# Three-layer hybrid of recurrent, convolutional and attention mixers with feed-forward blocks

A Trainium2 kernel in Tile, and a series of changes to it. Each change is traced through the code, then its result is given.

The residual stream stays in SBUF as eight feature-major tiles `self.h[d]` of 128 features by 512 tokens. `project` splits each fp32 weight tile, and finds each activation already split, into a high and a low float32r part, and adds three products per contraction block into one PSUM bank; `project_tokens` does the same with tokens on the partitions. `first_mix` joins gated linear attention, a short convolution and sliding-window attention, and each of two `second_mix` layers joins attention over 128 selected keys (`dsa`) with an HGRN recurrence, a feed-forward block following each. ScalarE makes the high parts and activations, VectorE and GpSimd do the elementwise work, TensorE multiplies and transposes, and the SP queue loads weights. Tiles come from tagged slots, and the order between engines follows from the tracked reads and writes of each tile.

## The inputs

The reference program's inputs, by name, type and shape:

~~~text
x: float32 [1, 512, 1024]
g_mix: float32 [1, 1024]
w_in: float32 [1, 1024, 7440]
gla_w_alpha: float32 [1, 16, 512]
gla_b_alpha: float32 [1, 512]
gla_norm_g: float32 [1, 512]
conv_w: float32 [1, 3, 512]
swa_sinks: float32 [1, 8]
w_gla_o: float32 [1, 512, 1024]
w_conv_o: float32 [1, 512, 1024]
w_swa_o: float32 [1, 512, 1024]
w_o: float32 [1, 1024, 1024]
g_ffn: float32 [1, 1024]
w_up: float32 [1, 1024, 5632]
ffn_conv_w: float32 [1, 3, 5632]
w_down: float32 [1, 2816, 1024]
g_final: float32 [1024]
positions_2: int32 [1, 512]
w_in_2: float32 [2, 1024, 5956]
w_proj_attn_2: float32 [2, 512, 1024]
w_proj_hgrn_2: float32 [2, 512, 1024]
w_out_2: float32 [2, 1024, 1024]
norm_mix_2: float32 [2, 1024]
norm_ffn_2: float32 [2, 1024]
q_norm_2: float32 [2, 64]
k_norm_2: float32 [2, 64]
hgrn_norm_2: float32 [2, 128]
hgrn_lower_bound_2: float32 [2, 512]
w_ffn_in_2: float32 [2, 1024, 5632]
w_ffn_out_2: float32 [2, 2816, 1024]
~~~

## The kernel

This version passes the check below. Parts that the changes do not touch are left out, as marked.

~~~python
import math
from contextlib import ExitStack, contextmanager
import numpy as np
import concourse.bass as bass
import concourse.tile as tile
from concourse import mybir
from concourse._compat import with_exitstack
F32 = mybir.dt.float32
F32R = mybir.dt.float32r
I32 = mybir.dt.int32
U8 = mybir.dt.uint8
AF = mybir.ActivationFunctionType
OP = mybir.AluOpType
AX = mybir.AxisListType
P = 128
T = 512
NT = 4
KD = 8
KF = 22
WARM = 12
ORDER = "xhX123kKqvQabcd"
EPS = 1e-6
NEG = -1e30
UNSEEN = -2e38
TAKEN = -3e38
VEC = {}
_n = 0
for _name, _w in (("g_mix", 8), ("g_ffn", 8), ("g_final", 8), ("norm_mix0", 8), ("norm_mix1", 8),
                  ("norm_ffn0", 8), ("norm_ffn1", 8), ("b_alpha", 4), ("gla_g", 4), ("conv_w", 12),
                  ("ffn_conv", 132), ("hgrn_norm", 2), ("lb0", 4), ("lb1", 4)):
    VEC[_name] = (_n, _n + _w)
    _n += _w
NVEC = _n
CST = {}
# ... lines 35 to 38 left out
NCST = _n
LEVELS = (1, 2, 4, 8, 16, 32)
def constants():
    c = np.zeros((P, NCST), np.float32)
    def put(name, a):
        c[:, CST[name][0]:CST[name][1]] = a
# ... lines 45 to 54 left out
    for h in LEVELS:
        n = np.repeat(np.arange(64 // h), h)[None, :]
        m.append((i // (2 * h) == n) & (i % (2 * h) < h))
    return c, np.concatenate(m, axis=1).astype(np.float32)
class Builder:
    def __init__(self, ctx, tc, A):
# ... lines 61 to 63 left out
        pool = lambda name, **kw: ctx.enter_context(tc.tile_pool(name=name, **kw))
# ... lines 65 to 75 left out
    def t(self, name, dtype=F32, shape=None):
        return self.bp.tile(shape or [P, T], dtype, name=name, tag="t", bufs=self.SLOTS["t"])
    SLOTS = {"t": 32, "i": 8, "g": 5, "h": 7, "a": 7}
    BANKS = {"h": 2, "a": 2}
    @contextmanager
    def on(self, lane):
        old, self.lane = self.lane, lane
        yield
        self.lane = old
    def mixing(self):
        self.lows = [self.nc.gpsimd, self.nc.gpsimd, self.nc.vector]
    def feeding(self):
        self.lows = [self.nc.vector]
    def i(self, name, dtype=F32, shape=None):
        return self.bp.tile(shape or [P, T], dtype, name=name, tag="i", bufs=self.SLOTS["i"])
    def g(self, name, dtype=F32, shape=None):
        return self.bp.tile(shape or [P, T], dtype, name=name, tag="g", bufs=self.SLOTS["g"])
    def u(self, name, dtype=F32, shape=None):
        return self.bp.tile(shape or [P, T], dtype, name=name, tag="u" + self.lane, bufs=self.SLOTS[self.lane])
    def small(self, name, n, bufs=3, dtype=F32):
        return self.sp.tile([P, n], dtype, name=name, tag=f"s{n}_{name}", bufs=bufs)
    def mm(self, shape=None):
        return self.pp.tile(shape or [P, T], F32, name="mm", tag="mm", bufs=4)
    def at(self, shape=None):
        return self.pp.tile(shape or [P, T], F32, name="at", tag="p" + self.lane, bufs=self.BANKS[self.lane])
    def vec(self, name, i=0):
        a = VEC[name][0] + i
        return self.vecs[:, a:a + 1]
    def cst(self, name):
        a, b = CST[name]
        return self.csts[:, a:b]
    def weights(self, src, n, w=P, pieces=False):
        nc = self.nc
        ws = []
        step = 512 // w if w < 512 // 2 else 1
        with self.tc.high_priority():
            raw = self.wp.tile([P, 1024], F32, name="wraw", tag="wraw", bufs=3)[:, 0:n * w].rearrange(
                "p (n w) -> p n w", n=n)
            if pieces:
                for k in range(n):
                    nc.sync.dma_start(raw[:, k, :], src[:, k, :])
            else:
                nc.sync.dma_start(raw, src)
            for k in range(0, n, step):
                m = min(step, n - k)
                wh, wl = [self.wp.tile([P, 512], F32R, name=a, tag=a, bufs=3)[:, 0:m * w].rearrange(
                    "p (m w) -> p m w", m=m) for a in ("whi", "wlo")]
                nc.scalar.copy(wh, raw[:, k:k + m, :])
                eng = self.lows[self.count % len(self.lows)]
                self.count += 1
                eng.tensor_tensor(wl, raw[:, k:k + m, :], wh.bitcast(F32), op=OP.subtract)
                ws += [(wh[:, i, :], wl[:, i, :]) for i in range(m)]
        return ws
    def project_tokens(self, src, X, out):
# ... lines 130 to 132 left out
        for k in range(0, KD, 2):
# ... lines 134 to 136 left out
            ws = self.first.pop(0) if self.first else self.weights(src[k // 2], 2, w)
            for i, (wh, wl) in zip((k, k + 1), ws):
                for t in range(NT):
                    xh, xl = [x[:, t * P:(t + 1) * P] for x in X[i]]
                    nc.tensor.matmul(ps[t][:, 0:w], xh, wl, start=i == 0, stop=False)
                    nc.tensor.matmul(ps[t][:, 0:w], xl, wh, start=False, stop=False)
                    nc.tensor.matmul(ps[t][:, 0:w], xh, wh, start=False, stop=i == KD - 1)
                    if i == KD - 1:
                        with self.tc.high_priority():
                            out(t, ps[t][:, 0:w], self.rcol[:, t:t + 1])
    def token_copies(self, src, X, name):
        tiles = [self.t(name) for _ in range(NT)]
        def out(t, ps, r):
            self.nc.scalar.activation(tiles[t][:, 0:ps.shape[1]], ps, AF.Copy, scale=r)
        self.project_tokens(src, X, out)
        return tiles
    def project(self, src, X):
        nc = self.nc
        n = len(X)
        ps = self.mm()
        for k in range(0, n, 8):
            e = min(k + 8, n)
            ws = self.weights(src[:, k:e, :] if n > 8 else src, e - k)
            for i, (wh, wl) in zip(range(k, e), ws):
                xh, xl = X[i]
                nc.tensor.matmul(ps, wl, xh, start=i == 0, stop=False)
                nc.tensor.matmul(ps, wh, xl, start=False, stop=False)
                nc.tensor.matmul(ps, wh, xh, start=False, stop=i == n - 1)
        return ps
    def evict(self, out, ps, other=None, scale=None):
        with self.tc.high_priority():
            other = self.rstd if other is None else other
            if scale is None:
                self.nc.vector.tensor_tensor(out, ps, other, op=OP.mult)
            else:
                self.nc.vector.scalar_tensor_tensor(out, ps, scale, other, op0=OP.mult, op1=OP.mult)
        return out
    def split(self, x, name, pool=False, alloc=None):
        alloc = alloc or self.t
        hi = alloc(name + "h", F32R)
        lo = alloc(name + "l", F32R)
        self.nc.scalar.copy(hi, x)
        (self.nc.gpsimd if pool else self.nc.vector).tensor_sub(lo, x, hi.bitcast(F32))
        return hi, lo
    def split_into(self, y, x, c):
        hi, lo = y
        self.nc.scalar.copy(hi[:, c], x)
        self.nc.vector.tensor_tensor(lo[:, c], x, hi.bitcast(F32)[:, c], op=OP.subtract)
    def scaled(self, ps, name, alloc=None):
        o = (alloc or self.t)(name)
        self.evict(o, ps)
        return o
    def rsqrt(self, v, n, y=None):
        nc = self.nc
        y = self.small("rsq_y", n) if y is None else y
        w = self.small("rsq_w", n)
        nc.vector.tensor_scalar(y.bitcast(I32), v.bitcast(I32), -0.5, 1597463007.0, op0=OP.mult, op1=OP.add)
        for _ in range(3):
            nc.vector.tensor_tensor(w, v, y, op=OP.mult)
            nc.vector.scalar_tensor_tensor(w, w, -0.5, y, op0=OP.mult, op1=OP.mult)
            nc.vector.scalar_tensor_tensor(y, w, 1.5, y, op0=OP.add, op1=OP.mult)
        return y
    def transpose4(self, src, dst, idx=None):
        ps = self.at([P, NT, P])
        for t in range(NT):
            self.nc.tensor.transpose(ps[:, t, :], src[:, t * P:(t + 1) * P], self.ident)
        if dst is not None:
            self.nc.scalar.copy(dst, ps)
        return ps
    def sum_squares(self, a):
        ps = self.at([P, NT, 2])
        for t in range(NT):
            self.nc.tensor.matmul(ps[:, t, :], a[:, t * P:(t + 1) * P], self.ones[:, 0:2], start=True, stop=True)
        return ps[:, :, 0]
    def broadcast(self, col, name):
        nc = self.nc
        dg = self.u("diag", shape=[P, NT, P])
        for t in range(NT):
            nc.vector.tensor_scalar(dg[:, t, :], self.ident, col[:, t:t + 1], None, op0=OP.mult)
        ps = self.at()
        nc.tensor.matmul(ps, self.ones, dg.rearrange("p t q -> p (t q)"), start=True, stop=True)
        o = self.t(name) if name == "rstd1" else self.xp.tile([P, T], F32, name=name, tag="rstd", bufs=1)
        nc.scalar.copy(o, ps)
        return o
    def squares(self, h, acc, d):
        nc = self.nc
        if d < len(acc):
            nc.scalar.activation(acc[d], h, AF.Square)
            return None
        sq = self.u("sq")
        nc.scalar.activation(sq, h, AF.Square)
        if d < KD - 1:
            a = acc[d % len(acc)]
            (nc.vector if d % 2 and len(acc) > 1 else nc.gpsimd).tensor_tensor(a, a, sq, op=OP.add)
            return None
        for a in [sq] + acc[1:]:
            nc.vector.tensor_tensor(acc[0], acc[0], a, op=OP.add)
        return acc[0]
    def make_x(self, d, h, g):
        nc = self.nc
        hi = self.xp.tile([P, T], F32R, name="xh", tag="xh", bufs=KD)
        lo = self.xp.tile([P, T], F32R, name="xl", tag="xl", bufs=KD)
        nc.scalar.activation(hi, h, AF.Copy, scale=g)
        nc.vector.scalar_tensor_tensor(lo, h, g, hi.bitcast(F32), op0=OP.mult, op1=OP.subtract)
        return hi, lo
    def normed(self, gname, update, n=1, defer=False):
        nc = self.nc
        acc = [self.u("acc") for _ in range(n)]
        X = []
        for d in range(KD):
            update(d)
            X.append(self.make_x(d, self.h[d], self.vec(gname, d)))
            parts = self.squares(self.h[d], acc, d)
        def finish():
            ss = self.sum_squares(parts)
            v = self.small("var", NT)
            nc.vector.tensor_scalar(v, ss, 1.0 / 1024, EPS, op0=OP.mult, op1=OP.add)
            self.rcol = self.small("rcol", NT, bufs=1)
            self.rstd = self.broadcast(self.rsqrt(v, NT, self.rcol), "rstd")
# ... lines 256 to 260 left out
    def normed_twice(self, g1, g2, update):
        nc = self.nc
        acc, acc2 = [self.u("acc")], [self.u("acc2")]
        X = []
# ... lines 265 to 287 left out
    def settle(self):
        for d in range(KD):
            self.nc.vector.tensor_tensor(self.h[d], self.h[d], self.pending, op=OP.mult)
        self.pending = None
    def setup(self):
        nc, A, cp = self.nc, self.A, self.cp
        self.vecs = cp.tile([P, NVEC], F32, name="vecs")
        self.csts = cp.tile([P, NCST], F32, name="csts")
        self.ident = self.cst("ident")
        self.ones = cp.tile([P, P], F32, name="ones")
        self.h = [self.hp.tile([P, T], F32, name=f"h{d}") for d in range(KD)]
# ... lines 299 to 313 left out
    def late_setup(self):
        nc, A, cp = self.nc, self.A, self.cp
        self.masks = cp.tile([P, NT * 640], U8, name="masks")
# ... lines 317 to 323 left out
        self.pos = cp.tile([P, NT], I32, name="pos")
        nc.sync.dma_start(self.pos, A["pos"])
        self.half = cp.tile([P, 6], F32, name="half")
# ... lines 327 to 329 left out
        self.sink = cp.tile([P, 8], F32, name="sink")
        nc.sync.dma_start(self.sink, A["rows"][:, 512:520])
    def chunk(self, ap, n=NT):
        return ap.rearrange("p (n c) -> p n c", n=n)
    def recurrence(self, qi, kl, dec, v, AT, gate, gain, scale, name):
# ... lines 335 to 340 left out
        S = self.u("rS", shape=[P, NT - 1, P])
# ... lines 342 to 362 left out
    def gla_head(self, B, q, k, v, gate, gain, name):
        nc = self.nc
        s = 1.0 / 16
        AT = self.u("AT")
        nc.gpsimd.memset(AT, 0.0)
        n = 8
        D = self.u("gD")
        nc.vector.tensor_tensor(self.chunk(D, n), self.chunk(B, n),
                                self.chunk(B, n)[:, :, 31:32].to_broadcast([P, n, 64]), op=OP.subtract)
        E = self.u("gE")
# ... lines 373 to 380 left out
        X = self.u("lvx")
# ... lines 382 to 389 left out
        E = self.u("rE")
# ... lines 391 to 394 left out
        D = self.u("rD")
# ... lines 396 to 399 left out
    def across(self, X, AT):
        ps = self.at([P, NT, 64])
        for t in range(NT):
            self.nc.tensor.matmul(ps[0:64, t, :], X[:, t * P:t * P + 64], X[:, t * P + 64:(t + 1) * P],
                                  start=True, stop=True)
        self.nc.vector.tensor_copy(self.chunk(AT)[0:64, :, 64:P], ps[0:64])
    def hgrn_head(self, F, q, k, v, gate, gain, name):
        nc = self.nc
        AT = self.u("AT")
# ... lines 409 to 413 left out
        G = self.u("hG")
        for i, h in enumerate(LEVELS + (64,)):
            n = T // (2 * h)
            X = self.u("lvx")
# ... lines 418 to 420 left out
            if h == 1:
                XY = X[:, 0:256].rearrange("p (n r) -> p n r", n=n)
# ... lines 423 to 429 left out
            else:
                nc.vector.tensor_tensor(Xv[:, :, 1, :], Fv[:, :, 1, :], qv[:, :, 1, :], op=OP.mult)
                nc.gpsimd.tensor_tensor(Xv[:, :, 0, :], Gv[:, :, 0, :], kv[:, :, 0, :], op=OP.mult)
                nc.gpsimd.tensor_tensor(Gv[:, :, 0, :], Gv[:, :, 0, :],
                                        Fv[:, :, 1, h - 1:h].to_broadcast([P, n, h]), op=OP.mult)
            nc.vector.tensor_tensor(Fv[:, :, 1, :], Fv[:, :, 1, :],
# ... lines 436 to 444 left out
            for t in range(NT):
                rhs = X[:, t * P:(t + 1) * P].rearrange("p (n s r) -> p n s r", n=m, s=2)[:, :, 1, :]
                nc.tensor.matmul(ps[0:r, t, :].rearrange("p (n r) -> p n r", n=m), X[:, t * P:t * P + r], rhs,
                                 start=True, stop=True)
            nc.vector.copy_predicated(Av[0:r, :, 1, :], mk[0:r], ps[0:r].rearrange("p t (n r) -> p (t n) r", n=m))
        dec = self.small("dec", NT)
        nc.vector.tensor_copy(dec, self.chunk(F)[:, :, P - 1])
        nc.vector.tensor_tensor(F, F, q, op=OP.mult)
        nc.gpsimd.tensor_tensor(G, G, k, op=OP.mult)
        return self.recurrence(F, G, dec, v, AT, gate, gain, 0.25, name)
    def scan(self, x, name):
        o = self.i(name)
        for t in range(NT):
            c = slice(t * P, (t + 1) * P)
            self.nc.vector.tensor_tensor_scan(o[:, c], self.ones, x[:, c], 0.0, op0=OP.mult, op1=OP.add)
        return o
    def swa(self, proj, X):
        nc, A = self.nc, self.A
        self.late_setup()
        bias = [self.t("alibi", shape=[P, 2, 2 * P]) for _ in range(4)]
        for m in range(4):
            for s in range(2):
                nc.vector.tensor_scalar(bias[m][:, s, :], self.cst("dist"), 2.0 ** -(2 * m + s + 1), None, op0=OP.mult)
        nsink = self.cp.tile([P, 8], F32, name="nsink")
        sink = self.sink
        nc.vector.tensor_scalar(nsink, sink, -1.0, None, op0=OP.mult)
        skv = self.token_copies(A["w_skv"], X, "skv")
        sk = self.t("sk")
        ps = self.at()
        pg = self.at()
        for t in range(NT):
            c = slice(t * P, (t + 1) * P)
            nc.tensor.transpose(ps[:, c], skv[t][:, 0:P], self.ident)
            nc.tensor.transpose(pg[0:16, c], skv[t][:, 2 * P:2 * P + 16], self.ident)
        nc.scalar.copy(sk, ps)
        self.ga = self.t("ga")[0:16, :]
        nc.scalar.copy(self.ga, pg[0:16, :])
        self.log_alphas()
        sq = [self.evict(self.t("sq"), proj(), scale=0.125) for _ in range(4)]
        y = [(self.t("ysh", F32R), self.t("ysl", F32R)) for _ in range(4)]
        for n in range(NT):
            w = P if n == 0 else 2 * P
            nm = self.small("nm", 8)
            Ls = {}
            for m2 in (0, 2):
                ps = [self.at([P, 2, 2 * P]) for _ in range(2)]
                L = [self.u("sL", shape=[P, 2, 2 * P]) for _ in range(2)]
                for m in range(2):
                    for s in range(2):
                        r = slice(64 * s, 64 * s + 64)
                        nc.tensor.matmul(ps[s][:, m, 0:w], sq[m2 + m][r, n * P:(n + 1) * P],
                                         sk[r, (n + 1) * P - w:(n + 1) * P], start=True, stop=True)
                for m in range(2):
                    for s in range(2):
                        hd = m2 + m + 4 * s
                        Ls[hd] = L[s][:, m, 0:w]
                        nc.vector.tensor_tensor_reduce(Ls[hd], ps[s][:, m, 0:w], bias[hd // 2][:, hd % 2, 2 * P - w:],
                                                       -1.0, 3e38, op0=OP.add, op1=OP.min, accum_out=nm[:, hd:hd + 1])
                for s in range(2):
                    pr = slice(m2 + 4 * s, m2 + 4 * s + 2)
                    nc.vector.tensor_tensor(nm[:, pr], nm[:, pr], nsink[:, pr], op=OP.min)
            den = self.small("den", 8)
# ... lines 507 to 510 left out
            for h2 in (0, 4, 2, 6):
                pt = self.at([P, 2, 2, P])
                for s in range(2):
                    hd = h2 + s
                    nc.scalar.activation(Ls[hd], Ls[hd], AF.Exp, scale=-1.0,
                                         bias=nm[:, hd:hd + 1], accum_out=den[:, hd:hd + 1])
                    for kb in range(w // P):
                        nc.tensor.transpose(pt[:, s, kb, :], Ls[hd][:, kb * P:(kb + 1) * P], self.ident)
                PT = self.u("sPT", shape=[P, 2, 2, P])
                nc.scalar.copy(PT[:, :, 0:w // P, :], pt[:, :, 0:w // P, :])
                for s in range(2):
                    hd = h2 + s
                    for kb in range(w // P):
                        nc.tensor.matmul(o[:, hd, :], PT[:, s, kb, :],
                                         skv[n + 1 - w // P + kb][:, P + 64 * (hd // 4):P + 64 * (hd // 4) + 64],
                                         start=kb == 0, stop=kb == w // P - 1)
            nc.vector.tensor_tensor(den, den, es, op=OP.add)
            nc.vector.reciprocal(den, den)
            on = self.u("son", shape=[P, 8, 64])
            nc.vector.tensor_tensor(on, o, den[:, :, None].to_broadcast([P, 8, 64]), op=OP.mult)
            ps = self.transpose4(on.rearrange("p n c -> p (n c)"), None)
            for m in range(4):
                self.split_into(y[m], ps[:, m, :], slice(n * P, (n + 1) * P))
        return y
    def log_alphas(self):
        nc = self.nc
        walpha = self.t("walpha")[0:16, :]
        nc.sync.dma_start(walpha, self.A["walpha"])
        self.logs, sigs = [], []
        for hd in range(4):
            ps = self.at()
            nc.tensor.matmul(ps, walpha[:, hd * P:(hd + 1) * P], self.ga, start=True, stop=True)
            x = self.t("alpha")
            nc.vector.tensor_scalar(x, ps, self.vec("b_alpha", hd), None, op0=OP.add)
            self.logs.append(x)
        for x in self.logs:
            a = self.u("sig")
            nc.scalar.activation(a, x, AF.Abs)
            nc.scalar.activation(a, a, AF.Sigmoid)
            nc.gpsimd.tensor_scalar(x, x, 0.0, None, op0=OP.min)
            sigs.append(a)
        for x, a in zip(self.logs, sigs):
            nc.scalar.activation(a, a, AF.Ln)
            nc.vector.tensor_tensor(x, x, a, op=OP.add)
    def first_mix(self, X):
        nc, A = self.nc, self.A
        W = A["w_in"]
        it = iter(range(W.shape[0]))
        proj = lambda: self.project(W[next(it)], X)
        gv = self.token_copies(A["w_gv"], X, "gv")
        with self.on("a"):
            yswa = self.swa(proj, X)
        ygla = []
        for hd in range(4):
            B = self.scan(self.logs[hd], "B")
            k = self.scaled(proj(), "gk", self.i)
            q = self.evict(self.i("gq"), proj(), scale=128 ** -0.5)
            v = [a[:, hd * P:(hd + 1) * P] for a in gv]
            g = self.silu2(proj(), "gr")
            ygla.append(self.gla_head(B, q, k, v, g, self.half[:, hd:hd + 1], "yg"))
        yconv = []
        for c in range(4):
# ... lines 573 to 575 left out
            self.evict(cc, proj())
            nc.gpsimd.tensor_tensor(cc, cc, cx, op=OP.mult)
            y = self.conv(cc, [self.vec("conv_w", 4 * i + c) for i in range(3)], self.u("cy"))
            cb = self.u("cb")
# ... lines 580 to 585 left out
    def conv(self, x, w, y):
        nc = self.nc
        nc.scalar.activation(y, x, AF.Copy, scale=w[2])
        nc.vector.scalar_tensor_tensor(y[:, 1:], x[:, :T - 1], w[1], y[:, 1:], op0=OP.mult, op1=OP.add)
        nc.vector.scalar_tensor_tensor(y[:, 2:], x[:, :T - 2], w[0], y[:, 2:], op0=OP.mult, op1=OP.add)
        return y
    def silu2(self, ps, name):
        x = self.scaled(ps, name, self.i)
        t = self.u("tanh")
        self.nc.scalar.activation(t, x, AF.Tanh, scale=0.5)
        self.nc.vector.scalar_tensor_tensor(x, t, 1.0, x, op0=OP.add, op1=OP.mult)
        return x
    def gate(self, src, X):
        g = self.g("gate")
        self.evict(g, self.project(src, X))
        self.nc.scalar.activation(g, g, AF.Tanh, scale=0.5)
        return g
    def merge(self, W, X, WO, y, acc, ahead, last):
        nc = self.nc
        G = [self.gate(W[m], X) for m in range(ahead)]
# ... lines 606 to 621 left out
    def residual(self, src, X, scale=1.0):
        def update(d):
            ps = self.project(src[d], X)
            h = self.h[d]
            with self.tc.high_priority():
                if scale == 1.0:
                    self.nc.vector.tensor_tensor(h, h, ps, op=OP.add)
                else:
                    self.nc.vector.scalar_tensor_tensor(h, ps, scale, h, op0=OP.mult, op1=OP.add)
        return update
    def act(self, j, x):
        return self.split(x, "act", alloc=self.t if j < 16 else self.i if j < 20 else self.g)
# ... lines 634 to 647 left out
    def second_ffn(self, l, X):
        nc, W = self.nc, self.A["w_ffn_in"][l]
        acts = []
        for j in range(KF):
            g = self.u("fg")
            self.evict(g, self.project(W[2 * j], X))
            nc.scalar.activation(g, g, AF.Silu)
            nc.gpsimd.tensor_tensor(g, g, self.rstd, op=OP.mult)
            a = self.u("act")
            self.evict(a, self.project(W[2 * j + 1], X), g)
            acts.append(self.act(j, a))
        return acts
    def rope_tables(self):
        nc, cp = self.nc, self.cp
        posf = cp.tile([P, NT], F32, name="posf")
        nc.vector.tensor_copy(posf, self.pos)
        self.cos2 = cp.tile([P, NT, 64], F32, name="cos2")
        self.sin2 = cp.tile([P, NT, 64], F32, name="sin2")
# ... lines 666 to 693 left out
    def bounds(self):
# ... lines 695 to 697 left out
        c = lambda name: self.cp.tile([P, 4], F32, name=name)
# ... lines 699 to 712 left out
    def rope(self, x, C, S, heads, out):
        nc = self.nc
        xv = x.rearrange("p (h d) -> p h d", d=64)
        o = self.u("rope1", shape=[P, heads, 64])
        o2 = self.u("rope2", shape=[P, heads, 64])
        b = lambda a, n: a[:, None, :].to_broadcast([P, heads, n])
        nc.gpsimd.tensor_tensor(o, xv, b(C, 64), op=OP.mult)
        nc.vector.tensor_tensor(o2[:, :, 0:32], xv[:, :, 32:64], b(S[:, 0:32], 32), op=OP.mult)
        nc.vector.tensor_tensor(o2[:, :, 32:64], xv[:, :, 0:32], b(S[:, 32:64], 32), op=OP.mult)
        nc.gpsimd.tensor_tensor(out, o, o2, op=OP.add)
    def attention_inputs(self, src, X, name):
        nc = self.nc
        xs = [self.t(name + "x") for _ in range(NT)]
        ss = self.small(name + "ss", 32, bufs=2)
        def out(t, ps, r):
            nc.scalar.activation(xs[t], ps, AF.Copy, scale=r)
            sq = self.u("asq", shape=[P, 8, 64])
            nc.scalar.activation(sq, ps.rearrange("p (h d) -> p h d", d=64), AF.Square, scale=r)
            nc.vector.reduce_sum(ss[:, t * 8:(t + 1) * 8], sq, axis=AX.X)
        self.project_tokens(src, X, out)
        return xs, ss
    def rotated(self, xs, ss, table):
        nc = self.nc
        nc.vector.tensor_scalar(ss, ss, 1.0 / 64, EPS, op0=OP.mult, op1=OP.add)
        r = self.rsqrt(ss, 32)
        for t in range(NT):
            o = self.u("aro", shape=[P, 8, 64])
            self.rope(xs[t], table[0][:, t, :], table[1][:, t, :], 8, o)
            nc.vector.tensor_tensor(o, o, r[:, t * 8:(t + 1) * 8, None].to_broadcast([P, 8, 64]), op=OP.mult)
            yield t, self.transpose4(o.rearrange("p h d -> p (h d)"), None)
    def dsa(self, l, X):
        nc, A = self.nc, self.A
        tabs = {}
        rows = self.u("rows")
        nc.sync.dma_start(rows[:, 0:256], A["rows"][:, l * 256:(l + 1) * 256])
        for s, name, sc in ((0, "aq", 0.125), (1, "ak", 1.0)):
            base = s * 128
            C = self.sp.tile([P, NT, 64], F32, name="tabC", tag=f"tabC{s}", bufs=1)
            S = self.sp.tile([P, NT, 64], F32, name="tabS", tag=f"tabS{s}", bufs=1)
# ... lines 752 to 754 left out
            nc.vector.scalar_tensor_tensor(S, self.sin2, sc, gs[:, None, :].to_broadcast([P, NT, 64]), op0=OP.mult, op1=OP.mult)
            tabs[name] = (C, S)
        got = {}
        bias = {0: self.cst("causal")}
        y = []
        def index_inputs():
            got["idx"] = self.token_copies(A["w_idx"][l], X, "idx")
        def index_rotate():
            idx = got["idx"]
            ikT = self.t("ikT")
            iqT = [self.t("iqT", shape=[P, 2, P]) for _ in range(NT)]
            iw = self.small("iw", 16, bufs=2)
            for t in range(NT):
                x = idx[t]
                nc.vector.tensor_scalar(iw[:, t * 4:(t + 1) * 4], x[:, 320:324], 1.0 / 16, None, op0=OP.mult)
                o = self.u("idxr", shape=[P, 6, 64])
                self.rope(x[:, 0:320], self.cos2[:, t, :], self.sin2[:, t, :], 5, o[:, 0:5, :])
                nc.vector.tensor_copy(o[:, 5, :], o[:, 4, :])
                of = o.rearrange("p h d -> p (h d)")
                ps = self.at([P, 3, P])
                for m in range(3):
                    nc.tensor.transpose(ps[:, m, :], of[:, m * P:(m + 1) * P], self.ident)
                nc.scalar.copy(iqT[t], ps[:, 0:2, :])
                nc.scalar.copy(ikT[:, t * P:(t + 1) * P], ps[:, 2, :])
            got["index"] = ikT, iqT, iw
        def select(i):
            ikT, iqT, iw = got["index"]
            w = (i + 1) * P
            sc = self.t("score")
            for h in range(4):
                r = slice(64 * (h % 2), 64 * (h % 2) + 64)
                ps = self.at()
                nc.tensor.matmul(ps[:, 0:w], iqT[i][r, h // 2, :], ikT[r, 0:w], start=True, stop=True)
                rl = self.u("rel")
                nc.scalar.activation(rl[:, 0:w], ps[:, 0:w], AF.Relu)
                iwc = iw[:, i * 4 + h:i * 4 + h + 1]
                if h == 0:
                    nc.vector.tensor_scalar(sc[:, 0:w], rl[:, 0:w], iwc, None, op0=OP.mult)
                else:
                    nc.vector.scalar_tensor_tensor(sc[:, 0:w], rl[:, 0:w], iwc, sc[:, 0:w], op0=OP.mult, op1=OP.add)
            nc.vector.tensor_tensor(sc[:, i * P:w], sc[:, i * P:w], self.cst("unseen"), op=OP.add)
            for r in range(16):
                m8 = self.small("m8", 8)
                nc.vector.max(m8, sc[:, 0:w])
                nc.vector.match_replace(sc[:, 0:w], m8, sc[:, 0:w], TAKEN)
            nc.vector.tensor_scalar(sc[:, 0:w], sc[:, 0:w], TAKEN, NEG, op0=OP.not_equal, op1=OP.mult)
            bias[i] = sc
        def inputs(j, name):
            got[name] = self.attention_inputs(A["w_tok"][l, j], X, name)
        def rotate_keys():
            kT = got["kT"] = [self.t("kT") for _ in range(4)]
            for t, ps in self.rotated(*got["ak"], tabs["ak"]):
                for m in range(4):
                    nc.scalar.copy(kT[m][:, t * P:(t + 1) * P], ps[:, m, :])
        def rotate_queries():
            qT = got["qT"] = []
            for t, ps in self.rotated(*got["aq"], tabs["aq"]):
                o = self.t("qT", shape=[P, 4, P])
                nc.scalar.copy(o, ps)
                qT.append(o)
        def values():
            got["av"] = self.token_copies(A["w_tok"][l, 2], X, "av")
        def gated_values():
            with self.on("h"):
                self.hv = self.token_copies(A["w_tok"][l, 3], X, "hv")
        def attend(i):
            qT, kT, av = got["qT"], got["kT"], got["av"]
            if not y:
                y.extend((self.t("yah", F32R), self.t("yal", F32R)) for _ in range(4))
            w = (i + 1) * P
            o = self.at([P, 8, 64])
            den = self.small("aden", 8)
            nm = self.small("anm", 8)
            for hd in range(8):
                r = slice(64 * (hd % 2), 64 * (hd % 2) + 64)
                ps = self.at()
                nc.tensor.matmul(ps[:, 0:w], qT[i][r, hd // 2, :], kT[hd // 2][r, 0:w], start=True, stop=True)
                L = self.u("aL")
                nc.vector.tensor_tensor_reduce(L[:, 0:w], ps[:, 0:w], bias[i][:, 0:w], -1.0, 3e38,
                                               op0=OP.add, op1=OP.min, accum_out=nm[:, hd:hd + 1])
                nc.scalar.activation(L[:, 0:w], L[:, 0:w], AF.Exp, scale=-1.0, bias=nm[:, hd:hd + 1],
                                     accum_out=den[:, hd:hd + 1])
                pt = self.at([P, NT, P])
                for kb in range(i + 1):
                    nc.tensor.transpose(pt[:, kb, :], L[:, kb * P:(kb + 1) * P], self.ident)
                PT = self.u("aPT", shape=[P, NT, P])
                nc.scalar.copy(PT[:, 0:i + 1, :], pt[:, 0:i + 1, :])
                for kb in range(i + 1):
                    nc.tensor.matmul(o[:, hd, :], PT[:, kb, :], av[kb][:, 64 * hd:64 * hd + 64],
                                     start=kb == 0, stop=kb == i)
            nc.vector.reciprocal(den, den)
            on = self.u("aon", shape=[P, 8, 64])
            nc.vector.tensor_tensor(on, o, den[:, :, None].to_broadcast([P, 8, 64]), op=OP.mult)
            ps = self.transpose4(on.rearrange("p n c -> p (n c)"), None)
            for m in range(4):
                self.split_into(y[m], ps[:, m, :], slice(i * P, (i + 1) * P))
        steps = dict(x=index_inputs, X=index_rotate, k=lambda: inputs(0, "ak"), K=rotate_keys,
                     q=lambda: inputs(1, "aq"), Q=rotate_queries, v=values, h=gated_values)
        for c in ORDER:
            if c in steps:
                steps[c]()
            elif c in "123":
                select(int(c))
            else:
                attend("abcd".index(c))
        return y
    def second_mix(self, l, X):
        nc, A = self.nc, self.A
        W = A["w_in2"][l]
        it = iter(range(W.shape[0]))
        proj = lambda: self.project(W[next(it)], X)
        with self.on("a"):
            yattn = self.dsa(l, X)
# ... lines 868 to 871 left out
        for hd in range(4):
            F = self.scaled(proj(), "hf", self.i)
# ... lines 874 to 876 left out
            if l:
                nc.gpsimd.tensor_scalar(k, k, self.om[:, hd:hd + 1], None, op0=OP.mult)
                nc.vector.tensor_scalar(F, F, self.om[:, hd:hd + 1], self.lb[:, hd:hd + 1], op0=OP.mult, op1=OP.add)
            q = self.silu2(proj(), "hq")
            v = [a[:, hd * P:(hd + 1) * P] for a in hv]
            g = self.silu2(proj(), "hg")
            yh.append(self.hgrn_head(F, q, k, v, g, self.half[:, 4 + l:5 + l], "yh"))
        acc = self.merge(A["w_gate2"][l, 0], X, A["w_po"][l, 0], yattn, None, 2, False)
        return self.merge(A["w_gate2"][l, 1], X, A["w_po"][l, 1], yh, acc, 4, True)
    def build(self, out):
        nc, A = self.nc, self.A
        self.setup()
        X = self.normed("g_mix", lambda d: None, 2, True)
        M = self.first_mix(X)
        X = self.normed("g_ffn", self.residual(A["w_o"], M, 0.5))
        self.rope_tables()
        self.bounds()
        self.feeding()
        acts = self.first_ffn(X)
        X = self.normed_twice("g_final", "norm_mix0", self.residual(A["w_down"], acts))
        for l in range(2):
            self.mixing()
            M = self.second_mix(l, X)
            X = self.normed(f"norm_ffn{l}", self.residual(A["w_out"][l], M, 0.5))
            self.feeding()
            acts = self.second_ffn(l, X)
            up = self.residual(A["w_ffn_out"][l], acts)
            if l == 0:
                X = self.normed("norm_mix1", up)
            else:
                for d in range(KD - 1):
                    up(d)
                    nc.sync.dma_start(out[d], self.h[d])
                d = KD - 1
                ps = self.project(A["w_ffn_out"][l][d], acts)
                for c in (slice(0, T // 2), slice(T // 2, T)):
                    nc.vector.tensor_tensor(self.h[d][:, c], self.h[d][:, c], ps[:, c], op=OP.add)
                    nc.sync.dma_start(out[d][:, c], self.h[d][:, c])
@with_exitstack
def model(ctx: ExitStack, tc: tile.TileContext, A, out):
    Builder(ctx, tc, A).build(out)
def column_tiles(w):
    k, n = w.shape
    return np.ascontiguousarray(w.reshape(k // P, P, n // P, P).transpose(2, 1, 0, 3))
def token_tiles(w):
    k, n = w.shape
    return np.ascontiguousarray(w.reshape(k // (2 * P), 2, P, n).transpose(0, 2, 1, 3))
def lay_out(x, g_mix, w_in, gla_w_alpha, gla_b_alpha, gla_norm_g, conv_w, swa_sinks, w_gla_o, w_conv_o,
            w_swa_o, w_o, g_ffn, w_up, ffn_conv_w, w_down, g_final, positions_2, w_in_2, w_proj_attn_2,
            w_proj_hgrn_2, w_out_2, norm_mix_2, norm_ffn_2, q_norm_2, k_norm_2, hgrn_norm_2,
            hgrn_lower_bound_2, w_ffn_in_2, w_ffn_out_2):
    a = {}
    a["xT"] = np.ascontiguousarray(x[0].T.reshape(KD, P, T))
    w = w_in[0]
    off = np.cumsum([0, 512, 512, 512, 512, 16, 512, 512, 512, 512, 128, 128, 3072])
    gq, gk, gv, gr, ga, cx, cb, cc, sq, sk, sv, gates = [w[:, off[i]:off[i + 1]] for i in range(12)]
    heads = sq.reshape(1024, 2, 4, 64).transpose(0, 2, 1, 3).reshape(1024, 512)
    part = lambda z, i: z[:, i * P:(i + 1) * P]
    cols = [heads] + [part(z, i) for i in range(4) for z in (gk, gq, gr)]
    for c in range(4):
        cols += [part(cx, c), part(cc, c), part(cb, c)]
    a["w_skv"] = token_tiles(np.concatenate([sk, sv, ga], axis=1))
    a["w_gv"] = token_tiles(gv)
    a["w_in"] = column_tiles(np.concatenate(cols, axis=1))
    a["w_gate"] = column_tiles(gates).reshape(3, KD, P, KD, P)
    a["w_mo"] = np.stack([column_tiles(z[0]) for z in (w_gla_o, w_conv_o, w_swa_o)])
    a["w_o"] = column_tiles(w_o[0])
    pairs = lambda z: column_tiles(z).reshape(2, KF, P, KD, P).transpose(1, 0, 2, 3, 4).reshape(2 * KF, P, KD, P)
    a["w_up"] = np.ascontiguousarray(pairs(w_up[0]))
    a["w_down"] = column_tiles(w_down[0])
    off = np.cumsum([0, 512, 512, 512, 256, 64, 4, 512, 512, 512, 512, 1024, 1024])
    ws, gs, idx, tok = [], [], [], []
    for l in range(2):
        w = w_in_2[l]
        aq, ak, av, iq, ik, iw, hq, hf, hi, hg, ga, gb = [w[:, off[i]:off[i + 1]] for i in range(12)]
        cols = [part(z, i) for i in range(4) for z in (hf, hq, hg)]
        idx.append(token_tiles(np.concatenate([iq, ik, iw], axis=1)))
        tok.append(np.stack([token_tiles(z) for z in (ak, aq, av, hi)]))
        ws.append(column_tiles(np.concatenate(cols, axis=1)))
        gs.append(np.stack([column_tiles(ga), column_tiles(gb)]))
    a["w_idx"] = np.stack(idx)
    a["w_tok"] = np.stack(tok)
# ... lines 959 to 978 left out
def kernel(**inputs):
# ... lines 980 to 983 left out
    A = {k: nc.dram_tensor(f"in_{k}", z.shape, mybir.dt.from_np(z.dtype), kind="ExternalInput").ap()
         for k, z in arrays.items()}
    out = nc.dram_tensor("out_0", (KD, P, T), F32, kind="ExternalOutput").ap()
# ... lines 987 to 992 left out
~~~

## The check

Each version is built for the chip and then run in the instruction-level simulator with its race detector on. The run must end, and the outputs must be finite and agree with the reference within bounds. A version can fail by a data race (a PSUM bank conflict among them), a semaphore race, a deadlock, NaN or inf, wrong values, a read of memory that it has not written, or a refusal by the build. The simulator fills memory that was never written with NaN and refuses most reads of bytes that still belong to an earlier tile. Tile gives a tile its slot at its first write; tiles of one tag take their slots in the order in which the code first writes them, while other ready work may be reordered; a deadlock over slots is found when the kernel is built.

## Change 1, to the kernel above

~~~diff
--- before.py
+++ after.py
@@ -917,7 +917,7 @@
     Builder(ctx, tc, A).build(out)
 def column_tiles(w):
     k, n = w.shape
-    return np.ascontiguousarray(w.reshape(k // P, P, n // P, P).transpose(2, 1, 0, 3))
+    return np.ascontiguousarray(w.reshape(k // P, P, n // P, P).transpose(2, 1, 0, 3)[..., ::-1])
 def token_tiles(w):
     k, n = w.shape
     return np.ascontiguousarray(w.reshape(k // (2 * P), 2, P, n).transpose(0, 2, 1, 3))
~~~

The change makes column_tiles reverse the order of the output columns inside every 128-wide tile of each weight it lays out. Two things are to be checked: whether each row of ps in residual belongs to the same feature as the row of h it is added to, and whether sq and sk hold matching features on the partitions they contract over in swa.

In `project` the stored tile is the stationary operand, so row p of `ps` is column p of that tile. With `[..., ::-1]` it carries feature 127-p of its group. The tile's row axis is not reversed: `make_x` takes row p of `self.h[d]`, and the matmuls contract it with weight row p, so that row must be feature 128d+p, as `xT` lays it out. `residual` adds `ps` to `h` row by row. Feature 128d+127-p is therefore added to feature 128d+p in all eight tiles.

`sq` comes from `column_tiles` too, while `sk` is a transpose of `skv`, whose weights `token_tiles` leaves unreversed. Tile m of `heads` has head m in columns 0 to 63 and head m+4 in columns 64 to 127. Reversed, rows 0 to 63 of `sq[m]` hold head m+4 from dimension 63 down to 0, against key head 0 from dimension 0 up in the same rows of `sk`.

The logits pair wrong heads and wrong dimensions, and the residual stream is scrambled as well, so the outputs are wrong.

Verdict: it gives wrong values.

Result: the version gave wrong values.

~~~text
output 0 (1, 512, 1024): relative error 1.412e+00 (under 2e-2 is asked for); farthest at (0, 108, 169): -65.31389617919922 for 57.01232147216797
~~~

## Change 2, to the kernel above

~~~diff
--- before.py
+++ after.py
@@ -158,10 +158,11 @@
             e = min(k + 8, n)
             ws = self.weights(src[:, k:e, :] if n > 8 else src, e - k)
             for i, (wh, wl) in zip(range(k, e), ws):
-                xh, xl = X[i]
-                nc.tensor.matmul(ps, wl, xh, start=i == 0, stop=False)
-                nc.tensor.matmul(ps, wh, xl, start=False, stop=False)
-                nc.tensor.matmul(ps, wh, xh, start=False, stop=i == n - 1)
+                xh, xl = [x[:, ::-1] for x in X[i]]
+                po = ps[:, ::-1]
+                nc.tensor.matmul(po, wl, xh, start=i == 0, stop=False)
+                nc.tensor.matmul(po, wh, xl, start=False, stop=False)
+                nc.tensor.matmul(po, wh, xh, start=False, stop=i == n - 1)
         return ps
     def evict(self, out, ps, other=None, scale=None):
         with self.tc.high_priority():
~~~

The change makes project read the moving operands xh and xl, and write the PSUM tile ps, through views reversed along the free axis. Two things are to be checked: whether a step of -1 is legal and correctly tracked for both the F32R moving operands and the view po, and whether every token's column lands in ps at the position its readers expect.

The views `x[:, ::-1]` and `ps[:, ::-1]` leave dim 0 at 128 rows and turn the free pair into step -1, count 512. The Trainium skill (SBUF — State Buffer) describes an engine operand as a start address with step and count pairs along the partition, aligned to its element size. Here the start is element 511, byte 2044, a multiple of 4, and -1 fits the 16-bit step field. Each view names exactly the 512 elements of its tile, so tracked reads and writes cover the same bytes as the plain tile. `po` starts and ends inside one 2 KiB bank; the clear by `start=i == 0` covers that bank, and the later matmuls add to the same elements.

Column j of the moving view is token 511-j, and column j of `po` is column 511-j of `ps`. A matmul maps moving column j to output column j, so token 511-j lands in `ps` column 511-j. All three products per block use reversed `xh` or `xl` with the same `po`, so their sums meet. `project` returns `ps` itself, and `evict` and `residual` read each token in its own column.

Verdict: it passes the check.

Result: the version passed the check.

## Change 3, to the kernel above

~~~diff
--- before.py
+++ after.py
@@ -18,7 +18,7 @@
 KD = 8
 KF = 22
 WARM = 12
-ORDER = "xhX123kKqvQabcd"
+ORDER = "xhX123kKqvQaQbQcQd"
 EPS = 1e-6
 NEG = -1e30
 UNSEEN = -2e38
@@ -203,6 +203,12 @@
         if dst is not None:
             self.nc.scalar.copy(dst, ps)
         return ps
+    def halves(self, even, odd, ps):
+        nc = self.nc
+        lo, hi = slice(0, P // 2), slice(P // 2, P)
+        for x, a, z in ((even, lo, hi), (odd, hi, lo)):
+            nc.gpsimd.memset(x[z], 0.0)
+            nc.scalar.copy(x[a], ps[a])
     def sum_squares(self, a):
         ps = self.at([P, NT, 2])
         for t in range(NT):
@@ -469,16 +475,17 @@
         sink = self.sink
         nc.vector.tensor_scalar(nsink, sink, -1.0, None, op0=OP.mult)
         skv = self.token_copies(A["w_skv"], X, "skv")
-        sk = self.t("sk")
+        sk = [self.t("sk") for _ in range(2)]
         ps = self.at()
         pg = self.at()
         for t in range(NT):
             c = slice(t * P, (t + 1) * P)
             nc.tensor.transpose(ps[:, c], skv[t][:, 0:P], self.ident)
             nc.tensor.transpose(pg[0:16, c], skv[t][:, 2 * P:2 * P + 16], self.ident)
-        nc.scalar.copy(sk, ps)
-        self.ga = self.t("ga")[0:16, :]
-        nc.scalar.copy(self.ga, pg[0:16, :])
+        self.halves(sk[0], sk[1], ps)
+        self.ga = self.t("ga")
+        nc.gpsimd.memset(self.ga, 0.0)
+        nc.scalar.copy(self.ga[0:16, :], pg[0:16, :])
         self.log_alphas()
         sq = [self.evict(self.t("sq"), proj(), scale=0.125) for _ in range(4)]
         y = [(self.t("ysh", F32R), self.t("ysl", F32R)) for _ in range(4)]
@@ -491,9 +498,8 @@
                 L = [self.u("sL", shape=[P, 2, 2 * P]) for _ in range(2)]
                 for m in range(2):
                     for s in range(2):
-                        r = slice(64 * s, 64 * s + 64)
-                        nc.tensor.matmul(ps[s][:, m, 0:w], sq[m2 + m][r, n * P:(n + 1) * P],
-                                         sk[r, (n + 1) * P - w:(n + 1) * P], start=True, stop=True)
+                        nc.tensor.matmul(ps[s][:, m, 0:w], sq[m2 + m][:, n * P:(n + 1) * P],
+                                         sk[s][:, (n + 1) * P - w:(n + 1) * P], start=True, stop=True)
                 for m in range(2):
                     for s in range(2):
                         hd = m2 + m + 4 * s
@@ -534,8 +540,9 @@
         return y
     def log_alphas(self):
         nc = self.nc
-        walpha = self.t("walpha")[0:16, :]
-        nc.sync.dma_start(walpha, self.A["walpha"])
+        walpha = self.t("walpha")
+        nc.gpsimd.memset(walpha, 0.0)
+        nc.sync.dma_start(walpha[0:16, :], self.A["walpha"])
         self.logs, sigs = [], []
         for hd in range(4):
             ps = self.at()
@@ -762,7 +769,7 @@
         def index_rotate():
             idx = got["idx"]
             ikT = self.t("ikT")
-            iqT = [self.t("iqT", shape=[P, 2, P]) for _ in range(NT)]
+            iqT = [self.t("iqT", shape=[P, 4, P]) for _ in range(NT)]
             iw = self.small("iw", 16, bufs=2)
             for t in range(NT):
                 x = idx[t]
@@ -774,7 +781,7 @@
                 ps = self.at([P, 3, P])
                 for m in range(3):
                     nc.tensor.transpose(ps[:, m, :], of[:, m * P:(m + 1) * P], self.ident)
-                nc.scalar.copy(iqT[t], ps[:, 0:2, :])
+                self.halves(iqT[t][:, 0:2, :], iqT[t][:, 2:4, :], ps[:, 0:2, :])
                 nc.scalar.copy(ikT[:, t * P:(t + 1) * P], ps[:, 2, :])
             got["index"] = ikT, iqT, iw
         def select(i):
@@ -782,9 +789,8 @@
             w = (i + 1) * P
             sc = self.t("score")
             for h in range(4):
-                r = slice(64 * (h % 2), 64 * (h % 2) + 64)
                 ps = self.at()
-                nc.tensor.matmul(ps[:, 0:w], iqT[i][r, h // 2, :], ikT[r, 0:w], start=True, stop=True)
+                nc.tensor.matmul(ps[:, 0:w], iqT[i][:, 2 * (h % 2) + h // 2, :], ikT[:, 0:w], start=True, stop=True)
                 rl = self.u("rel")
                 nc.scalar.activation(rl[:, 0:w], ps[:, 0:w], AF.Relu)
                 iwc = iw[:, i * 4 + h:i * 4 + h + 1]
@@ -806,12 +812,14 @@
             for t, ps in self.rotated(*got["ak"], tabs["ak"]):
                 for m in range(4):
                     nc.scalar.copy(kT[m][:, t * P:(t + 1) * P], ps[:, m, :])
-        def rotate_queries():
-            qT = got["qT"] = []
-            for t, ps in self.rotated(*got["aq"], tabs["aq"]):
-                o = self.t("qT", shape=[P, 4, P])
-                nc.scalar.copy(o, ps)
-                qT.append(o)
+        def rotate_query():
+            if "turn" not in got:
+                got["turn"] = self.rotated(*got["aq"], tabs["aq"])
+                got["qT"] = []
+            t, ps = next(got["turn"])
+            o = [self.t("qT", shape=[P, 4, P]) for _ in range(2)]
+            self.halves(o[0], o[1], ps)
+            got["qT"].append(o)
         def values():
             got["av"] = self.token_copies(A["w_tok"][l, 2], X, "av")
         def gated_values():
@@ -826,9 +834,8 @@
             den = self.small("aden", 8)
             nm = self.small("anm", 8)
             for hd in range(8):
-                r = slice(64 * (hd % 2), 64 * (hd % 2) + 64)
                 ps = self.at()
-                nc.tensor.matmul(ps[:, 0:w], qT[i][r, hd // 2, :], kT[hd // 2][r, 0:w], start=True, stop=True)
+                nc.tensor.matmul(ps[:, 0:w], qT[i][hd % 2][:, hd // 2, :], kT[hd // 2][:, 0:w], start=True, stop=True)
                 L = self.u("aL")
                 nc.vector.tensor_tensor_reduce(L[:, 0:w], ps[:, 0:w], bias[i][:, 0:w], -1.0, 3e38,
                                                op0=OP.add, op1=OP.min, accum_out=nm[:, hd:hd + 1])
@@ -849,7 +856,7 @@
             for m in range(4):
                 self.split_into(y[m], ps[:, m, :], slice(i * P, (i + 1) * P))
         steps = dict(x=index_inputs, X=index_rotate, k=lambda: inputs(0, "ak"), K=rotate_keys,
-                     q=lambda: inputs(1, "aq"), Q=rotate_queries, v=values, h=gated_values)
+                     q=lambda: inputs(1, "aq"), Q=rotate_query, v=values, h=gated_values)
         for c in ORDER:
             if c in steps:
                 steps[c]()
~~~

The change rotates queries one block per attend step and replaces partial-partition contractions with full ones over zero-padded tiles, mostly filled by halves. Two things are to be checked: whether the "t" slots hold all tiles live together in swa and in dsa, and whether each padded tile has its head's rows in place and zeros on every other row contracted.

Tag "t" has 32 slots. In `swa`, when `y` is first written, `gv`, `bias`, `skv`, the logs and `sq` hold four each, `sk` two and `y` eight: 30. `ga` and `walpha` were last read in `log_alphas`. In `dsa`, at the second `Q`, `hv`, `kT` and `av` hold four each, the scores three, unread "aqx" tiles three, `y` eight, the new pair two and, in the first of the two layers, "rstd1" one: at most 29. The first pair was last read in `attend(0)`. The generator in `got["turn"]` scales `ss` once and yields blocks 0 to 3 in turn, so `qT[i]` exists before `attend(i)`.

`halves` copies rows 0 to 63 into `even` and 64 to 127 into `odd`, and memsets the remaining 64 rows of each. `sk[s]` thus keeps only key head s, and `qT[i][hd % 2][:, hd // 2, :]` only head hd. For h of 0 to 3, `2 * (h % 2) + h // 2` is 0, 2, 1, 3, where `index_rotate` put those heads. `ga` and `walpha` are zeroed whole before rows 0 to 15 arrive. The opposite operands are written on all 128 rows, so padded rows add zero.

Verdict: it passes the check.

Result: the version passed the check.

## Change 4, on top of change 3

~~~diff
--- before.py
+++ after.py
@@ -789,8 +789,9 @@
             w = (i + 1) * P
             sc = self.t("score")
             for h in range(4):
+                r = slice(64 * (h % 2), 64 * (h % 2) + 64)
                 ps = self.at()
-                nc.tensor.matmul(ps[:, 0:w], iqT[i][:, 2 * (h % 2) + h // 2, :], ikT[:, 0:w], start=True, stop=True)
+                nc.tensor.matmul(ps[:, 0:w], iqT[i][r, h // 2, :], ikT[r, 0:w], start=True, stop=True)
                 rl = self.u("rel")
                 nc.scalar.activation(rl[:, 0:w], ps[:, 0:w], AF.Relu)
                 iwc = iw[:, i * 4 + h:i * 4 + h + 1]
~~~

The change makes select's score matmul contract over 64 partitions, indexing iqT by r and h // 2, while index_rotate still fills iqT through halves. Two things are to be checked: whether ikT[r, 0:w] holds the index keys for both values of h % 2, and whether iqT[i][r, h // 2, :] holds the query of head h for every h.

`index_rotate` runs `nc.vector.tensor_copy(o[:, 5, :], o[:, 4, :])` before it transposes, so block 2 of `ps` has the index key in rows 0 to 63 and again in rows 64 to 127. The copy into `ikT` keeps all 128 rows for each of the four token blocks. `ikT[r, 0:w]` is therefore the key for both values of `h % 2`.

For m of 0 and 1, block m of `ps` holds head 2m in rows 0 to 63 and head 2m+1 in rows 64 to 127. `halves` copies the lower rows to indices 0 and 1 of `iqT[t]` and memsets rows 64 to 127 there to 0.0; the odd heads go to indices 2 and 3. `select` reads index `h // 2`: 0, 0, 1, 1. Heads 0 and 2 read rows 0 to 63 and are right, but heads 1 and 3 read the zeroed rows.

Their `rel` is 0, so `sc` sums two heads of four, and the 16 rounds of eight maxima pick 128 keys by the wrong scores. `bias[1]` to `bias[3]` then admit wrong keys for tokens from 128 on, and the outputs are wrong.

Verdict: it gives wrong values.

Result: the version gave wrong values.

~~~text
output 0 (1, 512, 1024): relative error 2.454e-01 (under 2e-2 is asked for); farthest at (0, 329, 49): 23.302751541137695 for -8.414350509643555
~~~
